# A change to a kernel

A Trainium2 kernel in raw Bass. Each change is traced through the code before it is run; then its result is given, and at the end why.

## The inputs

From the reference program:

~~~python
D_MODEL = 1024
BATCH = 1
SEQ = 512
DEPTH = 1
HEAD_DIM = 64
N_HEADS_NSA = 8
N_KV_NSA = 2
GROUP_NSA = N_HEADS_NSA // N_KV_NSA
N_HEADS_DIL = 8
ROPE_THETA = 500000.0
ROPE_DIM = HEAD_DIM // 4
CMP_BLOCK = 32
CMP_STRIDE = 16
CMP_HIDDEN = 256
SLC_BLOCK = 64
SLC_TOPK = 16
WIN_NSA = 512
DIL_CONFIGS = ((128, 1), (512, 4), (2048, 16))
BAND_BLOCK = 128
SLC_CHUNK = 64
N_EXPERTS = 32
TOP_K = 4
D_FF = D_MODEL
SWIGLU_LIMIT = 7.0
SWIGLU_ALPHA = 1.702
RMS_EPS = 1e-6
NEG_INF = -1e30
FORCE_SCORE = 1e9
Q_NSA = N_HEADS_NSA * HEAD_DIM
KV_NSA = N_KV_NSA * HEAD_DIM
Q_DIL = N_HEADS_DIL * HEAD_DIM
MIX_WIDTH = Q_NSA + Q_DIL
IN_WIDTHS = (Q_NSA, KV_NSA, KV_NSA, KV_NSA, KV_NSA, KV_NSA, KV_NSA, 3 * N_HEADS_NSA, Q_DIL, Q_DIL, Q_DIL)
IN_WIDTH = sum(IN_WIDTHS)
IN_SPLITS = tuple(int(s) for s in np.cumsum(IN_WIDTHS)[:-1])
SCALE = HEAD_DIM ** -0.5
kernel_name = "hybrid_nsa_dilated_moe_layer"
_drawn_inputs = setup_inputs
def setup_inputs(seed: int = 0) -> dict:
    key = jax.random.key(seed)
    ks = jax.random.split(key, 26)
    f32 = jnp.float32
    L = DEPTH
    def nrm(k, shape, scale):
        return jax.random.normal(k, shape, f32) * scale
    def gain(k, shape):
        return 1.0 + 0.05 * jax.random.normal(k, shape, f32)
    start = jax.random.randint(ks[2], (BATCH, 1), 0, 2048, jnp.int32)
    return {
        "x": nrm(ks[0], (BATCH, SEQ, D_MODEL), 1.0),
        "c": nrm(ks[1], (BATCH, D_MODEL), 1.0),
        "positions": start + jnp.arange(SEQ, dtype=jnp.int32)[None, :],
        "w_ada": nrm(ks[3], (L, D_MODEL, 6 * D_MODEL), D_MODEL ** -0.5),
        "b_ada": nrm(ks[4], (L, 6 * D_MODEL), 0.02),
        "g_pre_mix": gain(ks[5], (L, D_MODEL)),
        "g_post_mix": gain(ks[6], (L, D_MODEL)),
        "g_pre_ffn": gain(ks[7], (L, D_MODEL)),
        "g_post_ffn": gain(ks[8], (L, D_MODEL)),
        "w_in": nrm(ks[9], (L, D_MODEL, IN_WIDTH), D_MODEL ** -0.5),
        "cmp_pos": nrm(ks[10], (L, CMP_BLOCK, HEAD_DIM), 0.1),
        "w_cmp_k1": nrm(ks[11], (L, CMP_BLOCK * HEAD_DIM, CMP_HIDDEN), (CMP_BLOCK * HEAD_DIM) ** -0.5),
        "w_cmp_k2": nrm(ks[12], (L, CMP_HIDDEN, HEAD_DIM), CMP_HIDDEN ** -0.5),
        "w_cmp_v1": nrm(ks[13], (L, CMP_BLOCK * HEAD_DIM, CMP_HIDDEN), (CMP_BLOCK * HEAD_DIM) ** -0.5),
        "w_cmp_v2": nrm(ks[14], (L, CMP_HIDDEN, HEAD_DIM), CMP_HIDDEN ** -0.5),
        "g_out_nsa": gain(ks[15], (L, Q_NSA)),
        "g_out_dil": gain(ks[16], (L, Q_DIL)),
        "w_o": nrm(ks[17], (L, MIX_WIDTH, D_MODEL), MIX_WIDTH ** -0.5),
        "w_router": nrm(ks[18], (L, D_MODEL, N_EXPERTS), D_MODEL ** -0.5),
        "b_router": nrm(ks[19], (L, N_EXPERTS), 0.01),
        "w_up": nrm(ks[20], (L, N_EXPERTS, D_MODEL, 2 * D_FF), D_MODEL ** -0.5),
        "b_up": nrm(ks[21], (L, N_EXPERTS, 2 * D_FF), 0.02),
        "w_down": nrm(ks[22], (L, N_EXPERTS, D_FF, D_MODEL), D_FF ** -0.5),
        "b_down": nrm(ks[23], (L, N_EXPERTS, D_MODEL), 0.02),
    }
def setup_inputs(seed=0):
    import zlib
    import numpy as np
    out = dict(_drawn_inputs(seed))
    spreads = {}
    factors = {'b_up': 6.024, 'b_down': 8.0}
    for name, (base, spread) in spreads.items():
        noise = np.random.default_rng([zlib.crc32(name.encode()), seed]).standard_normal(out[name].shape)
        drawn = base * np.exp(spread * noise) if base else spread * noise
        out[name] = __import__('jax').numpy.asarray(drawn.astype(out[name].dtype))
    for name, factor in factors.items():
        out[name] = (out[name] * factor).astype(out[name].dtype)
    return out
~~~

## The kernel

This version passes the check below. Parts that the changes do not touch are left out, as marked.

~~~python
from contextlib import ExitStack
import numpy as np
import concourse.bass as bass
from concourse import mybir
ALU = mybir.AluOpType
ACT = mybir.ActivationFunctionType
AX = mybir.AxisListType
F32 = mybir.dt.float32
BF16 = mybir.dt.bfloat16
I32 = mybir.dt.int32
U32 = mybir.dt.uint32
P = 128
SEQ = 512
D = 1024
NT = SEQ // P
KT = D // P
HD = 64
N_EXP = 32
TOP_K = 4
DFF = 1024
EPS = 1e-6
NEG = -1e30
SLOTS = 32
TILE = 4096
LIMIT = 7.0
ALPHA = 1.702
N_SLC, N_WIN, N_DIL = 0, 1, 2
MAGIC = 12582912.0
MAX_CH = 104
N_CYC = 10
N_PART = 4 * N_CYC + 2
C_ID, C_QUART, C_SEL4, C_KEEP = 0, 128, 129, 130
C_TRI, C_MB, C_MULT, C_CM, C_CV, C_US, C_INVF = 130, 258, 770, 1282, 1410, 1538, 1666
C_PCOL, C_TOK, C_KEYC, C_THIRD, C_ORD, C_SPLIT, C_KEYR, C_I96, C_LESS, C_ALL = 1675, 1676, 1677, 1678, 1679, 1680, 1681, 1713, 1818, 1820
def part_of_ranks():
    rank_at = [27, 24, 10, 5, 30, 14, 4, 21, 16, 1, 20, 13, 8, 26, 9, 2, 23, 11, 7, 19, 17, 0, 22, 15, 6, 28, 12, 3, 29, 18, 25]
    lead = rank_at[0]
    rank_at = [1, 0] + [r + 2 if r < lead else r + 1 for r in rank_at[1:]]
    start, split = np.zeros(N_EXP), np.zeros(N_EXP)
    for x, rank in enumerate(rank_at):
        cycle, n = divmod(x - 1, 3)
        start[rank] = 4 * cycle + (1, 2, 4)[n] if x else 0
        split[rank] = x > 0 and n == 0 and cycle < N_CYC
    return start, split
def shape_constants():
    t = np.zeros((P, C_ALL), np.float32)
    p = np.arange(P)
    q = np.arange(P)
    t[:, C_ID:C_ID + P] = np.eye(P)
    t[:, C_TRI:C_TRI + P] = np.where(q[None] <= p[:, None], 0.0, NEG)
    for blk in range(NT):
        dist = (NT - 1 - blk) * P + p[:, None] - q[None]
        mult = (dist >= 0) * ((dist <= 128).astype(int) + (dist % 4 == 0) + (dist % 16 == 0))
        t[:, C_MULT + blk * P:C_MULT + (blk + 1) * P] = mult
        t[:, C_MB + blk * P:C_MB + (blk + 1) * P] = np.where(mult > 0, 0.0, NEG)
    for i in range(NT):
        c = np.arange(32)
        ok = (c[None] * 16 + 31 <= (i * P + p)[:, None]) & (c[None] < 31)
        t[:, C_CV + 32 * i:C_CV + 32 * (i + 1)] = ok
        t[:, C_CM + 32 * i:C_CM + 32 * (i + 1)] = np.where(ok, 0.0, NEG)
    t[:, C_US:C_US + P] = p[:, None] < q[None]
    t[:, C_THIRD] = p // 3
    t[:, C_INVF:C_INVF + 8] = (np.float32(500000.0) ** (-np.arange(8, dtype=np.float32) / np.float32(8)))[None]
    t[::32, C_SEL4] = 1.0
    t[:, C_PCOL] = p
    t[:, C_TOK] = 4 * (P - p)
    first = np.where(np.arange(N_EXP) < 1, 65536.0, np.where(np.arange(N_EXP) < 2, 32768.0, 0.0))
    t[:, C_KEYR:C_KEYR + N_EXP] = (first - np.arange(N_EXP))[None]
    t[0:N_EXP, C_KEYC] = first - np.arange(N_EXP)
    t[:, C_I96:C_I96 + MAX_CH + 1] = np.arange(MAX_CH + 1)[None]
    t[0:N_EXP, C_ORD], t[0:N_EXP, C_SPLIT] = part_of_ranks()
    t[:, C_LESS], t[:, C_LESS + 1] = -0.5, 0.25
    t[0, C_LESS], t[0, C_LESS + 1] = -0.75, 0.6
    quarter = p // SLOTS
    t[:, C_QUART] = 4 * SEQ + quarter
    return t
def hybrid_layer(nc, a, out):
    x_d, c_d, pos_d = a["x"][0], a["c"], a["positions"]
    w_ada = a["w_ada"][0].rearrange("(p j) n -> p j n", j=KT)
    w_in = a["w_in"][0].rearrange("(kt p) n -> p kt n", p=P)
# ... lines 81 to 86 stand in the diff
    x2_d = nc.dram_tensor("x2_rows", (SEQ, D), F32).ap()
    acc_d = nc.dram_tensor("token_sums", (SEQ, D), F32).ap()
    bias_d = nc.dram_tensor("bias_parts", (N_EXP, 36, D // 4), BF16).ap()
    halves = acc_d.rearrange("s (h n) -> (s h) n", h=2)
    gbf_d = nc.dram_tensor("gain_row", (P, D), F32).ap()
    mod_d = nc.dram_tensor("mod_rows", (2, D), F32).ap()
    with ExitStack() as ctx:
        W_ALL = 53200
        arena = ctx.enter_context(nc.sbuf_tensor("arena", [P, W_ALL], F32))
        ps = ctx.enter_context(nc.psum_tensor("ps", [P, 8, 512], F32))
        def sem(name):
            return ctx.enter_context(nc.semaphore(name))
        def take(at, *shape, parts=P, dt=F32):
            n = int(np.prod(shape))
            v = arena[0:parts, at:at + (n if dt in (F32, I32, U32) else n // 2)]
            if dt != F32:
                v = v.bitcast(dt)
            if len(shape) > 1:
                names = "abcd"[:len(shape)]
                v = v.rearrange(f"p ({' '.join(names)}) -> p {' '.join(names)}",
                                **{k: s for k, s in zip(names[1:], shape[1:])})
            return v
        def bc(ap, axis, n):
            v = ap.unsqueeze(axis)
            shape = list(v.shape)
            shape[axis] = n
            return v.broadcast_to(shape)
        tiles = [[take((6 * (1 - par) + n) * TILE, *((2, 2 * D) if n < 4 else (4, D))) for n in range(6)]
                 for par in range(2)]
        PRE_AT, KEEP_AT = 10 * TILE, 12 * TILE
        stage = [take(0, NT, 512), take(2048, NT, 512)]
        xn = take(0, NT, D)
        cvec, ctmp = take(0, KT), take(KT, 3, KT)
        kdup = take(4096, NT, 6, 2, HD)
        ring = [take(8192, 4096), take(12288, 4096), take(20480, 4096)]
        qraw, qrot, qdil, kdil = [take(16384 + 2048 * n, 4, SEQ) for n in range(4)]
        kslc, kwin = take(24576, 2, SEQ), take(25600, 2, SEQ)
        kc = take(26624, 4, SEQ)
        blk = take(30720, 16, 4, 32)
        hT = take(32768, KT, SEQ)
        xs = take(36864, NT, D)
        gel_u, gel_t, gel_e = take(26624, 256), take(26880, 256), take(27136, 256)
        hidT, hidv = take(27392, 2, P), take(27648, 2, 2, 4, 32)
        p_cmp = take(16384, NT, 256)
        osq = take(4096, KT, SEQ)
        probs = take(26624, 4, 2, SEQ)
        oT = hT
        pcT = take(17408, 2, NT, P)
        w2k, w2v = take(7168, 2, 2, HD), take(7424, 2, HD)
        wv_half = [take(28672, 8, 256), take(4096, 8, 256)]
        bias_f = take(4096, 3 * D // 4)
        bias_b = take(26624, 3, 3 * D // 4, dt=BF16)
        gbf = take(6144, D)
        cur = [KEEP_AT]
        def put(*shape, parts=P, dt=F32):
            n = int(np.prod(shape))
            v = take(cur[0], *shape, parts=parts, dt=dt)
            cur[0] += n if dt in (F32, I32, U32) else (n + 1) // 2
            return v
        ck = put(C_KEEP)
        ident = ck[:, C_ID:C_ID + P]
        bsel = put(3, 4, SLOTS, dt=BF16)
        ab2 = put(16)
        ctab = put(3 * N_PART + 1, parts=1, dt=I32)
        fin = put(20)
        c_act = fin[:, 0:KT]
        biasw = put(4, D // 4, dt=BF16)
        gidx_all, gk = put(MAX_CH, dt=I32), put(NT, TOP_K)
        idxg, idxs, idxf = put(1, dt=I32), put(1, parts=SLOTS, dt=I32), put(1, dt=I32)
        MOE_AT = cur[0]
        xg_in, turned = put(256), put(KT, SLOTS)
        xgT = put(KT, SLOTS)
        sw_g, sw_s, act = put(2, P), put(2, P), put(2, P)
        actT = put(2, 4, SLOTS)
        repl = act.rearrange("p y n -> p (y n)").bitcast(BF16).rearrange("p (i n) -> p i n", n=P)
        in_chunk = take(cur[0], 16, MAX_CH, dt=BF16)
        row_all = take(cur[0] + 8 * MAX_CH, MAX_CH, parts=SLOTS, dt=I32)
        ybuf = put(D)[SLOTS:2 * SLOTS, :]
        gate_all = put(MAX_CH)
        in_slot = sw_g.rearrange("p y n -> p (y n)").bitcast(BF16).rearrange("p (n s) -> p n s", s=SLOTS)
# ... lines 167 to 189 left out
        ROUTE_AT = PRE_AT + TILE
# ... lines 191 to 236 left out
        FIN_AT = 0 * TILE
        acc_in, gained_y = take(FIN_AT, NT, D), take(FIN_AT + TILE, NT, D)
        result, squared = take(FIN_AT + 2 * TILE, NT, D), take(FIN_AT + 3 * TILE, D)
        x2fin, gbf_fin = take(FIN_AT + 4 * TILE, NT, D), take(FIN_AT + 5 * TILE, D)
# ... lines 241 to 245 left out
        at_ring = {item: n for n, (item, slot) in enumerate(RING)}
        IN_COLS = [(0, 512), (512, 1024), (1024, 1304), (1304, 1816), (1816, 2328), (2328, 2840)]
        def ring_view(n):
            (kind, m), slot = RING[n]
            v = ring[slot]
# ... lines 251 to 296 left out
        diag_ready, diag_ps, wo_ps, x2_ready, x2_out, xn2_out, logit_ps, mask_ready, count_ps, ctab_ready = [
            sem(n) for n in ("diag_ready", "diag_ps", "wo_ps", "x2_ready", "x2_out", "xn2_out", "logit_ps",
                             "mask_ready", "count_ps", "ctab_ready")]
        gx_in, gx_out = sem("gx_in"), sem("gx_out")
        tile_in = [[sem(f"tile_in{par}{n}") for n in range(6)] for par in range(2)]
        tile_used = [sem(f"tile_used{n}") for n in range(6)]
# ... lines 303 to 343 left out
        def _(sp):
# ... lines 345 to 357 left out
                sp.dma_start(posi[:, :], pos_d.rearrange("a (i p) -> p (a i)", p=P),
                             allow_slow_non_contiguous=True).then_inc(pos_in, 16)
            def load_rows():
                by_place = a["b_ada"][:, 3 * D:5 * D].rearrange("l (z p j) -> p (l z) j", z=2, p=P)
                sp.dma_start(vp[:, 0:2, :], by_place, allow_slow_non_contiguous=True).then_inc(wr_in, 16)
                sp.dma_start(vp[:, 2, :], a["g_pre_ffn"].rearrange("l (p j) -> p (l j)", p=P),
                             allow_slow_non_contiguous=True).then_inc(wr_in, 16)
                sp.dma_start(brow[:, :], a["b_router"].broadcast_to([P, 32])).then_inc(wr_in, 16)
            def slot_used(n):
                kind, m = RING[n][0]
                done, count = {"ada": (ada_ps if m < PE_ADA else row_sb, ADA_AT.get(m, 0) + 1), "in": (pj_ps, NT * (m + 1)), "c1": (hid_u, 1),
                               "wo": (wo_ps, 2 * (2 * NT - 1 + m))}[kind]
                sp.wait_ge(done, count)
            for n, ((kind, m), slot) in enumerate(RING):
                if before_in_slot(n):
                    slot_used(before_in_slot(n)[-1])
                if kind == "ada":
                    src = w_ada[:, :, m * 512:(m + 1) * 512]
                elif kind == "in":
                    src = w_in[:, :, IN_COLS[m][0]:IN_COLS[m][1]]
                elif kind == "c1":
                    src = w_c1[0]
                else:
                    src = w_o[:, :, m * 512:(m + 1) * 512]
                sp.dma_start(ring_view(n), src).then_inc(ring_in[slot], 16)
                if (kind, m) == ("ada", 3):
                    load_table()
                if (kind, m) == ("in", 1):
                    load_rows()
                    for dup in range(2):
                        sp.dma_start(w2k[:, :, dup, :], a["w_cmp_k2"][0].rearrange("(j p) d -> p j d", p=P))\
                          .then_inc(wr_in, 16)
                    sp.dma_start(w2v[:, :, :], a["w_cmp_v2"][0].rearrange("(j p) d -> p j d", p=P)).then_inc(wr_in, 16)
                    sp.dma_start(wr[:, :, :], a["w_router"][0].rearrange("(p k) e -> p k e", p=P)).then_inc(wr_in, 16)
                if (kind, m) == ("in", 5):
                    sp.wait_ge(gb_sb, 2)
                    sp.dma_start(gbf_d, gbf).then_inc(gbf_out, 16)
                if (kind, m) == ("ada", 9):
                    sp.wait_ge(bias_out, 96)
                    sp.dma_start(wv_half[0], w_c1[1][:, 0:8, :]).then_inc(wv_in, 16)
                if (kind, m) == ("ada", 10):
                    sp.wait_ge(tg_ps, at_group[("dup", 5)] + 1)
                    sp.dma_start(wv_half[1], w_c1[1][:, 8:16, :]).then_inc(wv_in, 16)
            def load_tile(n, par, e):
                part = w_up[n] if n < 4 else w_dn[n - 4]
                src = part[:, bass.ds(e, 1)] if not isinstance(e, int) else part[:, e:e + 1]
                sp.dma_start(take((6 * (1 - par) + n) * TILE, TILE), src.rearrange("p e n -> p (e n)"))\
                  .then_inc(tile_in[par][n], 16)
            def load_bias(b4, e):
                src = bias_d[bass.ds(e, 1)] if not isinstance(e, int) else bias_d[e:e + 1]
                sp.dma_start(biasw[0:36, b4, :], src.rearrange("e r n -> (e r) n")).then_inc(biasw_in[b4], 16)
            sp.wait_ge(bconst, BCONST)
            fill = halves.rearrange("(r p) n -> p r n", p=P)
            for half in range(2):
                sp.dma_start(fill[:, 4 * half:4 * half + 4], bc(zero, 1, 4)).then_inc(filled, 16)
            sp.wait_ge(osum_ps, 1)
            load_tile(0, 1, 1)
            load_tile(1, 1, 1)
            load_tile(4, 1, 1)
            load_tile(5, 1, 1)
            for i in range(NT):
                sp.wait_ge(x2_ready, i + 1)
                sp.dma_start(x2_d[i * P:(i + 1) * P, :], xs[:, i, :]).then_inc(x2_out, 16)
                sp.wait_ge(xn_ready, NT + i + 1)
                if i:
                    sp.wait_ge(xn2_out, 16 * i)
                sp.dma_start(xn2_d[4 * i * P:4 * (i + 1) * P, :].rearrange("(p h) n -> p (h n)", h=4), yrow[i % 2])\
                  .then_inc(xn2_out, 16)
                if i == 0:
                    load_tile(0, 0, 0)
                    load_tile(1, 0, 0)
                if i == NT - 2:
                    slot_used(at_ring[("wo", 0)])
                    load_tile(2, 1, 1)
                    slot_used(at_ring[("wo", 1)])
                    load_tile(3, 1, 1)
            def of_place(table, q, lo, hi):
                return sp.value_load(ctab[0:1, bass.ds(q + table, 1)] if not isinstance(q, int)
                                     else ctab[0:1, q + table:q + table + 1], min_val=lo, max_val=hi)
            sp.wait_ge(bias_out, 96)
# ... lines 438 to 448 stand in the diff
            sp.wait_ge(ctab_ready, 1)
            sp.wait_ge(idx_ready, 2)
            sp.wait_ge(gate_ready, 3)
            load_tile(5, 0, 0)
            def load_expert(q, done, par, slot):
                e = of_place(ORD, q, 0, N_EXP - 1)
# ... lines 455 to 464 stand in the diff
                load_expert(cyc * 4 + 4, cyc * 4 + 3, 1, 3)
                load_expert(cyc * 4 + 5, cyc * 4 + 4, 0, 0)
            sp.wait_ge(gbf_out, 16)
            total = of_place(FIRST, N_PART, N_PART, MAX_CH - 3)
            sp.wait_ge(tile_used[5], of_place(FIRST, N_PART - 1, N_PART - 1, MAX_CH - 4))
            sp.dma_start(gbf_fin, gbf_d).then_inc(x2_back, 16)
            sp.dma_start(x2fin, x2_d.rearrange("(i p) n -> p i n", p=P)).then_inc(x2_back, 16)
            sp.wait_ge(written, total * 16 + FILLED)
            for i in range(NT):
                sp.dma_start(acc_in[:, i, :], acc_d[P * i:P * (i + 1)])\
                  .then_inc(fin_in[i], 16)
            for i in range(NT):
                sp.wait_ge(fin_dve, i + 1)
                sp.dma_start(out[i * P:(i + 1) * P, :], result[:, i, :]).then_inc(out_done, 16)
            sp.wait_ge(out_done, 16 * NT)
        @block.gpsimd
        def _(pool):
            pool.wait_ge(ring_in[0], 32)
            pool.dma_start(bias_f[:, 0:512], a["b_up"][0].rearrange("e (h n) -> (e h) n", h=4)).then_inc(bias_in, 16)
            pool.dma_start(bias_f[:, 512:768], a["b_down"][0].rearrange("e (h n) -> (e h) n", h=4)).then_inc(bias_in, 16)
            pool.memset(onesb, 1.0).then_inc(bconst, 1)
            pool.memset(ones_f, 1.0).then_inc(bconst, 1)
            pool.memset(biasw, 0.0).then_inc(bconst, 1)
            pool.memset(zero, 0.0).then_inc(bconst, 1)
            pool.wait_ge(bias_in, 32)
            pool.wait_ge(ev_dve, 4)
            for part in range(3):
                split = bias_b[:, part, :]
                pool.tensor_copy(split, bias_f).then_inc(bias_split, 1)
                pool.wait_ge(bias_split, 2 * part + 1)
                if part < 2:
                    pool.tensor_tensor(bias_f, bias_f, split, ALU.subtract).then_inc(bias_split, 1)
                    pool.wait_ge(bias_split, 2 * part + 2)
            for part in range(3):
                up_rows = bass.AP(bias_d.tensor, bias_d.offset + part * 256,
                                  [[36 * 256, N_EXP], [6 * 256, 4], [3 * 256, 2], [1, 256]])
                down_rows = bass.AP(bias_d.tensor, bias_d.offset + (24 + part) * 256,
                                    [[36 * 256, N_EXP], [3 * 256, 4], [1, 256]])
                pool.dma_start(up_rows, bias_b[:, part, 0:512]).then_inc(bias_out, 16)
                pool.dma_start(down_rows, bias_b[:, part, 512:768]).then_inc(bias_out, 16)
            pool.wait_ge(pos_in, 32)
            pool.wait_ge(consts_in, 16)
            pool.tensor_copy(identb, ident).then_inc(bconst, 1)
            for dst, at, n in ((trib, C_TRI, P), (usb, C_US, P), (mb_b, C_MB, 512), (cm_b, C_CM, P),
                               (expb[:, 0:1], C_PCOL, 1)):
                pool.tensor_copy(dst, const(at, n)).then_inc(bconst, 1)
            pool.tensor_copy(ordb[:, 0:32], const(C_ORD, 1).broadcast_to([P, 32])).then_inc(bconst, 1)
            pool.tensor_copy(ordb[:, 32:33], const(C_SPLIT, 1)).then_inc(bconst, 1)
            pool.tensor_scalar(tokb[:, :, 0], const(C_TOK, 1).broadcast_to([P, NT]), -1.0, None, ALU.mult)\
                .then_inc(bconst, 1)
            for i in range(NT):
                pool.memset(tokb[:, i, 1:2], -4.0 * P * (NT - 1 - i)).then_inc(bconst, 1)
            pool.tensor_scalar(bsel.rearrange("p y g s -> p (y g) s"), bc(const(C_I96, 12), 2, SLOTS),
                               const(C_THIRD, 1), None, ALU.is_equal).then_inc(bconst, 1)
            pool.wait_ge(bias_out, 96)
            pool.memset(blk[:, :, :, 31:32], 0.0).then_inc(blk_zero, 1)
            def add_squares(pr):
                if pr % 4:
                    dst = osq[:, pr // 4 * 4, :]
                    pool.wait_ge(o_sq, pr + 1)
                    pool.tensor_tensor(dst, dst, osq[:, pr, :], ALU.add).then_inc(sq_added, 1)
                    pool.wait_ge(sq_added, pr - pr // 4)
            for u, (ty, pr, rows) in enumerate(units):
                pool.wait_ge(scl_ready, u + 1)
                for n, (i, at) in enumerate(rows):
                    pb = probs[:, u % 4, 1, span(i, at)]
                    ins = pool.tensor_scalar(pb, pb, scl[:, u % 4, 2 * n + 1:2 * n + 2], None, ALU.mult)
                ins.then_inc(scaled_pool, 1)
                if u - 4 in pair_last:
                    add_squares(pair_last[u - 4])
            add_squares(6)
            add_squares(7)
            pool.wait_ge(pv_done, UNITS)
            for i in range(NT):
                pool.tensor_scalar(repl[0:32, i].rearrange("p (g s) -> p g s", g=4), bc(ident[0:32, 0:32], 1, 4),
                                   4.0 * P * (NT - i) if i else 1.0, None, ALU.mult).then_inc(repl_ready, 1)
            pool.memset(xg_in, 0.0).then_inc(rows_zero, 1)
            pool.tensor_copy(idxs, const(C_PCOL, 1)[0:SLOTS]).then_inc(row_idx_moved, 1)
            pool.wait_ge(rows_zero, 1)
            pool.wait_ge(row_idx_moved, 1)
            def scatter(sums, rows):
                pool.indirect_dma_start(sums, bass.IndirectOffsetOnAxis(idxs, 0), rows, None,
# ... lines 547 to 550 left out
            def gather(rows):
                pool.indirect_dma_start(xg_in, None, xn2_d, bass.IndirectOffsetOnAxis(rows, 0),
# ... lines 553 to 563 left out
            def add_rows(c):
                pool.wait_ge(written, c * 16 + FILLED)
                pool.sem_inc(turn, 1)
                pool.tensor_copy(idxs, row_all[:, bass.ds(c, 1)]).then_inc(row_idx_moved, 1)
# ... lines 568 to 573 left out
            with pool.Fori(0, total) as c:
                pool.wait_ge(gathered, c * 16 + 48)
                pool.sem_inc(turn, 1)
                pool.tensor_copy(idxg, gidx_all[:, bass.ds(c + 3, 1)]).then_inc(idx_moved, 1)
# ... lines 578 to 583 left out
        def _(act_e):
# ... lines 585 to 740 left out
            with act_e.Fori(0, total) as c:
# ... lines 742 to 744 left out
                act_e.wait_ge(tile_used[5], c + 1)
                act_e.wait_ge(written, c * 16 + FILLED)
                act_e.sem_inc(act_turn, 1)
                for g in range(4):
                    rows = slice(SLOTS * g, SLOTS * (g + 1))
                    ins = act_e.activation(ybuf[:, 256 * g:256 * (g + 1)], ps[rows, 5, 0:256], ACT.Copy,
                                           scale=gate_all[rows, bass.ds(c, 1)])
# ... lines 752 to 766 left out
        def _(v):
# ... lines 768 to 928 left out
            for q in range(4):
                src = bass.AP(kc.tensor, kc.offset + q * SEQ, [[kc.ap[0][0], P], [2, 16], [16, 31]])
# ... lines 931 to 1062 left out
            v.wait_ge(logit_ps, 1)
# ... lines 1064 to 1071 left out
            def route(i):
                v.wait_ge(logit_ps, i + 2)
# ... lines 1074 to 1212 left out
            with v.Fori(0, total) as c:
# ... lines 1214 to 1238 left out
                v.wait_ge(tile_used[3], c + 1)
# ... lines 1240 to 1280 left out
        def _(pe):
# ... lines 1282 to 1312 left out
            def turn_tiles(part):
                for kt in part:
# ... lines 1315 to 1558 left out
            ins.then_inc(logit_ps, 1)
# ... lines 1560 to 1570 left out
            def logits(i):
# ... lines 1572 to 1576 left out
                ins.then_inc(logit_ps, 1)
# ... lines 1578 to 1581 left out
            pe.wait_ge(o_ev, 8)
            wo = [arrived(("wo", n)) for n in range(2)]
            for i in range(NT):
                for n in range(2):
                    t = 2 * i + n
                    for grp in range(2):
                        if t >= 2:
                            pe.wait_ge((y_nsa, y_sum)[grp], t - 1)
                        for j in range(4):
                            kt = grp * 4 + j
                            ins = pe.matmul(ps[:, t % 2 * 2 + grp, :], oT[:, kt, i * P:(i + 1) * P], wo[n][:, kt, :],
                                            start=(j == 0), stop=(j == 3))
                        ins.then_inc(wo_ps, 1)
                        if t == 0 and grp == 0:
                            square_sums()
                    if i:
                        (turn_x2, logits)[n](i - 1)
            pe.wait_ge(y_nsa, 2 * NT - 1)
            keep_warm(5)
            turn_x2(NT - 1)
            keep_warm(2)
            logits(NT - 1)
            keep_warm(4)
            pe.wait_ge(mask_ready, NT)
            for i in range(NT):
                for j in range(i + 1):
                    pe.matmul(ps[:, 5, 32 * i:32 * (i + 1)], usb if j == i else onesb, maskb[:, j, :],
                              start=(j == 0), stop=(j == i))
            for i in range(NT):
                pe.matmul(ps[:, 6, 0:32], onesb, maskb[:, i, :], start=(i == 0), stop=(i == NT - 1))
            for i in range(NT):
                ins = pe.matmul(ps[0:32, 6, 32:33], maskb[:, i, :], onesb[:, 0:1], start=(i == 0), stop=(i == NT - 1))
            ins.then_inc(count_ps, 1)
            pe.wait_ge(order_sb, FIRST_IN)
            for i in range(NT):
                for g in range(4):
                    ins = pe.matmul(ps[SLOTS * g:SLOTS * (g + 1), 1, 0:2], first_slot[:, i, :], tokb[:, i, :],
                                    start=(i == 0), stop=(i == NT - 1))
            ins.then_inc(order_ps, 1)
            pe.wait_ge(order_sb, ABOVE)
            pe.matmul(ps[0:32, 7, 0:32], onesb[0:32, 0:32], above, start=True, stop=True).then_inc(order_ps, 1)
            pe.wait_ge(order_sb, AT_RANK)
            pe.matmul(ps[0:32, 7, 64:66], at_rank, ordb[0:32, 31:33], start=True, stop=True)
            pe.matmul(ps[0:32, 7, 32:64], ordb[0:32, 0:32], at_rank, start=True, stop=True).then_inc(order_ps, 1)
            pe.wait_ge(order_sb, LATER)
            pe.matmul(ps[:, 7, 96:128], n_b[0], later, start=True, stop=False)
            pe.matmul(ps[:, 7, 96:128], n_b[1], later2, start=False, stop=True)
            pe.matmul(ps[:, 7, 128:160], n_b[0], next1, start=True, stop=True)
            pe.matmul(ps[:, 7, 160:192], n_b[0], identb[0:32, 0:32], start=True, stop=True).then_inc(order_ps, 1)
            pe.wait_ge(order_sb, TABLES)
            pe.matmul(ps[0:1, 4, ORD:ORD + N_PART], expb[0:32, 0:1], at_pos[0], start=True, stop=True)
            for n in range(2):
                pe.matmul(ps[0:1, 4, NCH:NCH + N_PART], n_b[n][:, 0:1], at_pos[n], start=(n == 0), stop=(n == 1))
            for n in range(2):
                ins = pe.matmul(ps[0:1, 4, FIRST:FIRST + N_PART + 1], n_b[n][:, 0:1], before_pos[n][:, 0:N_PART + 1],
                                start=(n == 0), stop=(n == 1))
            ins.then_inc(order_ps, 1)
            keep_warm(8)
            pe.wait_ge(pick_ready, 1)
            for i in range(1, NT):
                for k in range(TOP_K):
                    n = TOP_K * (i - 1) + k
                    pe.matmul(ps[0:32, 3, MAX_CH * i:MAX_CH * (i + 1)], in_slot[:, n, :], in_chunk[:, n, :],
                              start=(k == 0), stop=(k == TOP_K - 1))
            pe.wait_ge(pick_ready, 2)
            for n in range(16):
                ins = pe.matmul(ps[0:32, 3, 0:MAX_CH], in_slot[:, n, :], tok_chunk[:, n, :], start=(n == 0), stop=(n == 15))
            ins.then_inc(pick_ps, 1)
            keep_warm(1)
            pe.wait_ge(picked_sb, 1)
            pe.wait_ge(repl_ready, NT)
            for i in range(NT):
                ins = pe.matmul(ps[:, 2, 0:MAX_CH], repl[0:32, i, :], picked[:, i, :], start=(i == 0),
                                stop=(i == NT - 1))
            ins.then_inc(spread_ps, 1)
            for m in range(3):
                pe.wait_ge(gate_ready, m + 1)
                for n in range(16):
                    ins = pe.matmul(ps[0:32, 6, 0:MAX_CH], in_slot_gate[m][:, n, :], in_chunk[:, n, :],
                                    start=(m == 0 and n == 0), stop=(m == 2 and n == 15))
# ... lines 1662 to 1668 stand in the diff
                chunks = of_part(NCH, 1, 16)
                first = of_part(FIRST, 0, MAX_CH)
                with pe.Fori(0, chunks) as j:
                    c = first + j
                    def out_of(bank, g):
                        return ps[SLOTS * g:SLOTS * (g + 1), bank, 0:256]
# ... lines 1675 to 1681 stand in the diff
                                ins = pe.matmul(out_of(y, g), xgT[:, 2 * n + k, :],
                                                tiles[par][n][:, k, at:at + 256],
                                                start=(n == 0 and k == 0), stop=False)
                        if y:
                            ins.then_inc(tile_used[n], 1)
                        if n == 3:
                            pe.wait_ge(biasw_in[slot], bias_loads)
                            for g in range(4):
                                ins = pe.matmul(out_of(y, g), bsel[:, y, g, :], biasw[:, slot, :],
                                                start=False, stop=True)
                            ins.then_inc(up_ps[y], 1)
                    pe.wait_ge(y_ready, c + 1)
                    for g in range(4):
                        pe.matmul(out_of(5, g), bsel[:, 2, g, :], biasw[:, slot, :], start=True, stop=False)
                    for y in range(2):
                        pe.wait_ge(actT_ready[y], c + 1)
                        pe.wait_ge(tile_in[par][4 + y], loads)
                        for k in range(4):
                            for g in range(4):
                                ins = pe.matmul(out_of(5, g), actT[:, y, k, :],
# ... lines 1702 to 1715 stand in the diff
def kernel(**inputs):
    import concourse.bacc as _bacc
    from concourse.bass_utils import run_bass_kernel_spmd as _run
    nc = _bacc.Bacc("TRN2", target_bir_lowering=False, num_devices=1)
    arrays, args = {}, {}
    for name in _INS:
        arr = np.ascontiguousarray(inputs[name])
        arrays[f"in_{name}"] = arr
        args[name] = nc.dram_tensor(f"in_{name}", arr.shape, mybir.dt.from_np(arr.dtype), kind="ExternalInput").ap()
    out = nc.dram_tensor("out_y", (SEQ, D), F32, kind="ExternalOutput").ap()
    hybrid_layer(nc, args, out)
    r = _run(nc, [arrays], core_ids=[0])
    return np.asarray(r.results[0]["out_y"]).reshape(1, SEQ, D)
~~~

## The check

Each version is built for the chip and then run in the instruction-level simulator with its race detector on. The run must end, and the outputs must be finite and agree with the reference within bounds. A version can fail by a data race, a semaphore race, a deadlock, NaN or inf, wrong values, a read of memory that it has not written, or a refusal by the build. The simulator fills memory that was never written with NaN and refuses most reads of bytes that still belong to an earlier tile.

## Change 1, to the kernel above

~~~diff
--- before.py
+++ after.py
@@ -81,6 +81,7 @@
     w_o = a["w_o"][0].rearrange("(kt p) n -> p kt n", p=P)
     w_c1 = [a[n][0].rearrange("(m p) n -> p m n", p=P) for n in ("w_cmp_k1", "w_cmp_v1")]
     w_up = a["w_up"][0].rearrange("e (p z j) n -> z p e (j n)", p=P, z=4)
+    w_up2 = a["w_up"][0].rearrange("e (p z j) n -> z p e (j n)", p=P, z=2)
     w_dn = a["w_down"][0].rearrange("e (y p g) n -> y p e (g n)", p=P, y=2)
     consts = nc.inline_tensor(shape_constants(), name="shape_table").ap()
     xn2_d = nc.dram_tensor("xn2_rows", (4 * SEQ, D // 4), F32).ap()
@@ -438,11 +439,11 @@
             sp.wait_ge(bconst, BCONST)
             load_bias(2, 1)
             load_bias(0, 0)
+            sp.wait_ge(logit_ps, NT + 1)
+            load_tile(2, 0, 0)
             sp.wait_ge(tile_tr, TILE_2 + 2 * NT)
             sp.wait_ge(x2_out, 16 * NT)
             load_tile(3, 0, 0)
-            sp.wait_ge(logit_ps, NT + 1)
-            load_tile(2, 0, 0)
             sp.wait_ge(xn2_out, 16 * NT)
             sp.wait_ge(mask_ready, NT)
             load_tile(4, 0, 0)
@@ -455,10 +456,17 @@
                 used = of_place(FIRST, done, 1, MAX_CH)
                 if par:
                     load_bias(slot, e)
-                for n in range(6):
+                for n in (0, 1):
                     sp.wait_ge(tile_used[n], used)
-                    if not par and n == 4:
-                        load_bias(slot, e)
+                    load_tile(n, par, e)
+                sp.wait_ge(tile_used[2], used)
+                sp.wait_ge(tile_used[3], used)
+                sp.dma_start(take((6 * (1 - par) + 2) * TILE, 2 * TILE), w_up2[1][:, bass.ds(e, 1)].rearrange("p e n -> p (e n)"))\
+                  .then_inc(tile_in[par][3], 16)
+                if not par:
+                    load_bias(slot, e)
+                for n in (4, 5):
+                    sp.wait_ge(tile_used[n], used)
                     load_tile(n, par, e)
             with sp.Fori(0, N_CYC) as cyc:
                 load_expert(cyc * 4 + 2, cyc * 4 + 1, 1, 1)
@@ -1662,7 +1670,7 @@
             ins.then_inc(gate_ps, 1)
             pe.wait_ge(idx_ready, 1)
             pe.wait_ge(ctab_ready, 1)
-            def part(q, par, slot, loads, bias_loads):
+            def part(q, par, slot, loads, bias_loads, with_third):
                 def of_part(table, lo, hi):
                     at = ctab[0:1, q + table:q + table + 1] if isinstance(q, int) else ctab[0:1, bass.ds(q + table, 1)]
                     return pe.value_load(at, min_val=lo, max_val=hi)
@@ -1675,7 +1683,7 @@
                     pe.wait_ge(xgT_ready, c + 1)
                     for y, n in UP_ORDER:
                         if y == 0:
-                            pe.wait_ge(tile_in[par][n], loads)
+                            pe.wait_ge(tile_in[par][3 if n == 2 and with_third else n], loads)
                         for k in range(2):
                             for g in range(4):
                                 at = y * D + 256 * g
@@ -1702,14 +1710,14 @@
                                                 tiles[par][4 + y][:, k, 256 * g:256 * (g + 1)],
                                                 start=False, stop=(y == 1 and k == 3))
                         ins.then_inc(tile_used[4 + y], 1)
-            part(0, 1, 2, 16, 16)
-            part(1, 0, 0, 16, 16)
+            part(0, 1, 2, 16, 16, False)
+            part(1, 0, 0, 16, 16, False)
             pe_only = bass.OrderedEngineSet([pe.engine])
             with nc.Fori(0, N_CYC, engines=pe_only, hint_back_edge=True) as cyc:
-                part(cyc * 4 + 2, 1, 1, cyc * 32 + 32, cyc * 16 + 16)
-                part(cyc * 4 + 3, 0, 0, cyc * 16 + 16, cyc * 16 + 16)
-                part(cyc * 4 + 4, 1, 3, cyc * 32 + 48, cyc * 16 + 16)
-                part(cyc * 4 + 5, 0, 0, cyc * 16 + 32, cyc * 16 + 32)
+                part(cyc * 4 + 2, 1, 1, cyc * 32 + 32, cyc * 16 + 16, True)
+                part(cyc * 4 + 3, 0, 0, cyc * 16 + 16, cyc * 16 + 16, True)
+                part(cyc * 4 + 4, 1, 3, cyc * 32 + 48, cyc * 16 + 16, True)
+                part(cyc * 4 + 5, 0, 0, cyc * 16 + 32, cyc * 16 + 32, True)
 _INS = ["x", "c", "positions", "w_ada", "b_ada", "g_pre_mix", "g_post_mix", "g_pre_ffn", "g_post_ffn", "w_in",
         "cmp_pos", "w_cmp_k1", "w_cmp_k2", "w_cmp_v1", "w_cmp_v2", "g_out_nsa", "g_out_dil", "w_o", "w_router",
         "b_router", "w_up", "b_up", "w_down", "b_down"]
~~~

### Trace

1. Hunks in diff order.
 - Hunk 1 adds `w_up2`, a DRAM view of `w_up` with z=2.
 - Hunk 2 moves `sp.wait_ge(logit_ps, NT + 1)` and `load_tile(2, 0, 0)` ahead of the `tile_tr` and `x2_out` waits. It touches arena floats 32768..36863.
 - Hunk 3 rewrites the loop of `load_expert`: tiles 0 and 1 singly, tiles 2 and 3 by one DMA that increments `tile_in[par][3]`, then the bias of par 0, then tiles 4 and 5. It touches `tile_used`, `tile_in`, `biasw`, `biasw_in`.
 - Hunk 4 gives `part` an argument `with_third`.
 - Hunk 5 makes tile 2's wait use `tile_in[par][3]` when that argument is true.
 - Hunk 6 passes False for parts 0 and 1 and True in the cycle loop.

2. Does `w_up2[1]` hold the rows of tiles 2 and 3 in order? With z=4, j is 2 and the row is 8p + 2z + j, so tile 2 holds 8p+4, 8p+5 and tile 3 holds 8p+6, 8p+7. With z=2, j is 4 and the row is 8p + 4z + j, so `w_up2[1]` holds 8p+4..8p+7. Each row has 2048 floats, so a partition gets 8192 floats = 2*TILE. The first 4096 are tile 2 and the rest tile 3. The target `take((6 * (1 - par) + 2) * TILE, 2 * TILE)` covers floats 8192..16383 for par 1 and 32768..40959 for par 0, exactly tiles 2 and 3 of each set. Shapes are [128, 8192] on both sides, and each partition run is 32 KiB contiguous in DRAM. It is an fp32 copy without cast on SP, which the hardware queue allows. The values are right.

3. Do the counts on `tile_in` agree? For par 1, tile 3 has 16 from `load_tile(3, 1, 1)`. Cycle 0 adds 16 at q=2 and 16 at q=4, giving 32 and 48. The waits are `cyc * 32 + 32` = 32 and `cyc * 32 + 48` = 48. In cycle 9 they are 320 and 336, and the increments give 16 + 19*16 = 320 and 336. For par 0, the initial 16 serves parts 1 and 3. The load at q=5 gives 32, and `cyc * 16 + 32` = 32. At cycle 9 it is 176 = 16 + 10*16. `tile_in[par][2]` stays at 16, and only parts 0 and 1 wait on it, with 16. Part 3 of cycle 0 reads the initially loaded tile 2 of par 0 and waits on tile 3's semaphore. Part 1 has already waited for `tile_in[0][2]` on the same engine, and its chunk count is at least 1 by `value_load(..., 1, 16)`. Closed.

4. Can the combined load overwrite tile 2 or 3 while it is read? It waits for both `tile_used[2]` and `tile_used[3]` at `used`, the chunks before part `done`. The increments sit on the y=1 matmuls of each chunk, and PE matmuls complete in program order. Could the tile 3 wait, met before tile 2 is loaded, deadlock? `used` counts only chunks of earlier parts, whose tiles and biases SP issued before. For q=2 that is part 0; for q=4 parts 0..2, whose last needs q=2, already issued; for q=5 parts 0..3, with part 3 on data already present. No cycle arises.

5. Hunk 2: is floats 32768..36863 free once `logit_ps` reaches NT+1? `oT = hT` lies there, and the output projection reads it. PE issues every `wo` matmul before `logits(NT - 1)`, whose last matmul gives the last increment, and PE completes in order. `xs` begins at 36864, so the `x2_out` wait guards tile 3 and not tile 2. The transposes counted by `tile_tr` feed the logits, though their destination and the body of `logits` are left out; nothing printed shows a later use of this range. The logits do not need tile 3's load, so no deadlock comes from the new order.

6. The bias load in hunk 3. Before, for par 0, the order was `sp.wait_ge(tile_used[4], used)`, then `load_bias(slot, e)`, then the tile 4 load. Now it is waits on `tile_used[2]` and `tile_used[3]`, the combined DMA, `load_bias(slot, e)`, and only then the wait on `tile_used[4]`. Is slot 0 of `biasw` still read after `tile_used[3]` has been met?

7. PE's chunk body, in order: at y=1, n=3 the last up matmul carries `ins.then_inc(tile_used[n], 1)`. After it come `bsel[:, y, g, :], biasw[:, slot, :]` for the up bias, then `pe.wait_ge(y_ready, c + 1)`, then four matmuls `pe.matmul(out_of(5, g), bsel[:, 2, g, :], biasw[:, slot, :], start=True, stop=False)`. `tile_used[4]` is incremented after those, on the y=0 down matmul. So `tile_used[4]` covered both bias reads, and `tile_used[3]` covers neither.

8. Cycle 0 with real numbers, taking one chunk per part. `load_expert(5, 4, 0, 0)` reads `used` = FIRST at 4, which is 4 chunks (parts 0..3). Part 3 has par 0, slot 0 and c = 3. Its last up matmul takes `tile_used[3]` to 4. SP is then free to issue the combined DMA and `load_bias(0, e)`, which writes `biasw[0:36, 0, :]`. PE still has the y=1 up bias matmuls of part 3 to run, then the wait for `y_ready` of 4, then the down bias matmuls on `biasw[:, 0, :]`.

9. Does anything else order this write after those reads? The previous SP waits, from `load_expert(4, 3, 1, 3)`, reach only the chunks before part 3. The 4 MiB combined DMA issued first is no fence: the Trainium skill states that nothing orders DMAs across engines and that the same queue does not order completion. PE's wait on `biasw_in[0]` is at least `cyc * 16 + 16` = 16, already met by expert 0's load, so it holds nothing back. The write and the reads are unordered, in every cycle.

10. Are the other bias slots affected? Slot 1 at q=6 is rewritten after `load_expert(5, ...)` has waited for `tile_used[5]` through part 3, beyond part 2, its last reader. Slot 3 at q=8 is written after waits through at least part 5 for q=6 and its predecessors: part 4's use is passed by `load_expert(6, 5, ...)`. Both close; only slot 0 is open.

11. Weighing. The view, tile counts and tile reuse hold. The fault is the bias DMA into slot 0, released by `tile_used[3]` while the same chunk's up and down bias matmuls still read that slot. No schedule supplies the missing order, so the race detector should report it in the first cycle. Wrong bias values would be only a possible consequence. The forecast is a data race on `biasw` between SP's DMA and PE.

Verdict before the run: it fails with a data race (chance of passing: 4 in 100).

### Result

The version failed with a data race.

~~~text
RaceCondition: Single-core race (core 0)
WRITE(arena) without proper synchronization with prior op READ(arena) which is PE instruction #2168, but this WRITE is only synchronized with PE instructions through #2160. The current op is SDMA packets on HWDGE queue of SP (qSPDynamicHW) engines 0,1,2,3,4,5,6,7,8,9,10,11 (#86 on engine 0).
Prior Instruction I-5013 :  PE Matmult out=[dt.float32@ps_set+395776:[[4096, 32], [1, 256]]] in=[dt.bfloat16@arena_set+99274:[[106400, 128], [1, 256]], dt.bfloat16@arena_set+98916:[[106400, 128], [1, 32]]] start_tensor_calc=True stop_tensor_calc=False tile_size=(128, 32) tile_position=(0, 96) 
Current Instruction I-361 :  SP DMACopy out=[dt.bfloat16@arena_set+99274:[[106400, 36], [1, 256]], R64[SP_bcreg0_lo:SP_bcreg0_hi]] in=[dt.bfloat16@bias_parts_set:R[SP_tmp_359][[256, 36], [1, 256]], R64[SP_bcreg0_lo:SP_bcreg0_hi]] queue=qSPDynamicHW mode=Copy oob_is_err=True cce_op=AluOpType.bypass single_packet=False ant_dge_precooked=True  update:S[biasw_in0]+=16
~~~

## Trying a fix

Steps 6 to 8 found it. Element 99274 starts slot 0 of `biasw`; PE #2168 is the last down-bias matmul (`bsel[:, 2, 3, :]`, bank 5), eight matmuls after #2160, the one releasing `tile_used[3]`. The bias DMA needs the wait on `tile_used[4]` before it.

~~~diff
--- before.py
+++ after.py
@@ -464,8 +464,8 @@
                 sp.dma_start(take((6 * (1 - par) + 2) * TILE, 2 * TILE), w_up2[1][:, bass.ds(e, 1)].rearrange("p e n -> p (e n)"))\
                   .then_inc(tile_in[par][3], 16)
-                if not par:
-                    load_bias(slot, e)
                 for n in (4, 5):
                     sp.wait_ge(tile_used[n], used)
+                    if not par and n == 4:
+                        load_bias(slot, e)
                     load_tile(n, par, e)
             with sp.Fori(0, N_CYC) as cyc:
~~~

The y=0 down matmul that increments `tile_used[4]` follows all reads of slot 0 in its chunk, so the bias DMA becomes ordered after them. No count changes, and `used` covers only parts whose bias loads are already issued, so no deadlock follows. The combined load keeps its place and its semaphore. The remaining risk is a fault in later cycles or at the kernel's end that the early stop hid; the counts traced through cycle 9 make that unlikely. Chance of passing: 94 in 100.

The patched version passed the check.

The run confirms that the restored guard closes the race through all cycles in the simulator; the patched version was not run on a chip. It cures the fault and gives up only issuing the par 0 bias before the wait on `tile_used[4]`. That increment comes somewhat later than the last bias read, on the y=0 down matmuls, and the tile 4 load waits for it anyway. The combined load and the earlier `load_tile(2, 0, 0)` stay; no run tested either hunk alone.

## Why change 1 failed

A DMA that refills a buffer must be ordered after the last read of that same buffer, as by a wait for an increment on that read or on a later compute instruction of the same in-order engine. Before the change, the wait on `tile_used[4]` kept this rule. A chip could be harmed too: no wait holds the DMA back, and the Trainium skill's architecture overview says that engines run in parallel and synchronize only through semaphores. The failing version was not run on a chip, so wrong biases there were not observed.

The trace in hindsight. Step 7 decided it, with steps 8 and 9.

Step 10 is false in "waits through at least part 5": `load_expert(6, 5, ...)` waits for FIRST at 5, which covers parts 0 to 4. Slot 3's last reader is part 4, so the closure stands.

Steps 7 and 8 took the n=3, y=1 matmul as the last up matmul while `UP_ORDER` is left out; the gap of eight in the message supports it. Step 5 rested on left-out lines, among them the body of `logits`. The patched version keeps that reordering and the combined load and passes, which settles both for the simulator in that version.

To carry over. When a load is moved to an earlier semaphore wait, or waits are merged around it, find the last read of that load's own buffer, on whichever engine, and check that the increment now awaited comes with that read or, on a compute instruction, after it; a wait that frees a weight tile need not free the bias slot.
